# A change to a kernel

A Trainium2 kernel in raw Bass. Each change is traced through the code before it is run; then its result is given, and at the end why.

## The inputs

From the reference program:

~~~python
D_MODEL = 1024
BATCH = 1
SEQ = 512
DEPTH = 1
EPS = 1e-6
NEG_INF = -1e30
FORCE_SCORE = 1e4
N_BRANCH = 3
GMLP_WIDTH = 1024
GMLP_GROUPS = 4
GMLP_GROUP_DIM = GMLP_WIDTH // GMLP_GROUPS
GMLP_CHUNK = 128
NSA_HEADS = 16
NSA_KV_GROUPS = 4
NSA_HEAD_DIM = 64
NSA_HPG = NSA_HEADS // NSA_KV_GROUPS
NSA_Q_WIDTH = NSA_HEADS * NSA_HEAD_DIM
NSA_KV_WIDTH = NSA_KV_GROUPS * NSA_HEAD_DIM
CMP_BLOCK = 32
CMP_STRIDE = 16
CMP_HIDDEN = 256
SEL_BLOCK = 64
SEL_TOP_N = 16
WINDOW = 512
NSA_Q_CHUNK = 64
RNN_WIDTH = 1024
RNN_HEADS = 16
RNN_HEAD_DIM = RNN_WIDTH // RNN_HEADS
CONV_WIDTH = 4
LRU_C = 8.0
D_FF = -(-8 * D_MODEL // (3 * 256)) * 256
IN_SPLITS = (GMLP_WIDTH, GMLP_WIDTH, NSA_Q_WIDTH, 6 * NSA_KV_WIDTH, N_BRANCH * NSA_HEADS, RNN_WIDTH, RNN_WIDTH, N_BRANCH * D_MODEL)
D_IN = sum(IN_SPLITS)
DEPTH_2 = 2
HEAD_DIM = 64
N_HEADS_A = 8
N_HEADS_B = 8
N_KV_HEADS_B = 2
DILATED_BRANCHES = ((128, 1), (512, 4), (2048, 16))
WINDOW_B = 128
REL_BUCKETS = 32
RWKV_HEAD = 64
def setup_inputs(seed=0):
    out = dict(first_inputs(seed))
    for name, value in second_inputs(seed + 1).items():
        if name != "x":
            out[name + "_2"] = value
    return out
def setup_inputs(seed=0):
    import zlib
    import numpy as np
    out = dict(_drawn_inputs(seed))
    spreads = {}
    factors = {'gmlp_ln_b': 2.707,
     'nsa_pe_k': 8.0,
     'rnn_ba': 4.947,
     'rnn_bx': 3.595,
     'attn_sink_2': 8.0,
     'rk_gn_w_2': 2.744,
     'rk_gn_b_2': 6.57,
     'rk_w1_2': 6.127,
     'rk_w2_2': 5.954}
    for name, (base, spread) in spreads.items():
        noise = np.random.default_rng([zlib.crc32(name.encode()), seed]).standard_normal(out[name].shape)
        drawn = base * np.exp(spread * noise) if base else spread * noise
        out[name] = __import__('jax').numpy.asarray(drawn.astype(out[name].dtype))
    for name, factor in factors.items():
        out[name] = (out[name] * factor).astype(out[name].dtype)
    return out
~~~

## The kernel

This version passes the check below. Parts that the changes do not touch are left out, as marked.

~~~python
import math
import numpy as np
import concourse.bass as bass
from concourse import mybir
F32 = mybir.dt.float32
F32R = mybir.dt.float32r
BF16 = mybir.dt.bfloat16
ALU = mybir.AluOpType
ACT = mybir.ActivationFunctionType
AX = mybir.AxisListType
P = 128
S = 512
D = 1024
NB = D // P
QT = S // P
PIECE = 2048
UNIT = 1024
RING = 3
# ... lines 19 to 22 left out
NFF = DFF // P
HFF = NFF // 2
# ... lines 25 to 29 left out
CH = 64
# ... lines 31 to 40 left out
RAW = ("wk1", "wv1")
# ... lines 42 to 53 left out
PIECES, PIECE0, SPLIT, SPLIT0 = [], {}, [], {}
for _name, _total in STREAM:
    PIECE0[_name] = len(PIECES)
    if _name not in RAW:
        SPLIT0[_name] = len(SPLIT)
    for _a in range(0, _total, PIECE):
        if _name not in RAW:
            SPLIT += [(_name, len(PIECES), _b) for _b in range(0, min(PIECE, _total - _a), UNIT)]
        PIECES.append((_name, _a, min(PIECE, _total - _a)))
GROUP_OF = {n: i for i, names in enumerate(GROUPS) for n in names}
GROUP_END = [max(s for s, (n, _, _) in enumerate(SPLIT) if n in names) + 1 for names in GROUPS]
SEAMS = (("w_o", "w_fi0"), ("w_fo1", "w_a2"), ("w_ao", "w_m100"))
ENTRY = {}
for _, _name in SEAMS:
    ENTRY.update({SPLIT0[_name] - 1 + _j: _j for _j in range(3)})
ENTRY[SPLIT0["w_m110"]] = 1
# ... lines 70 to 80 stand in the diff
NVEC = sum(n for _, n in VECS)
class Signals:
    def __init__(self, nc):
        self.nc, self.sems, self.counts, self.values = nc, {}, {}, {}
# ... lines 85 to 91 left out
    def at(self, *event):
        if self.counting:
            return self.values.get(event)
        return self.values[event]
class Lane:
    def __init__(self, name, e, signals):
        self.name, self.e, self.signals, self.met, self.newest = name, e, signals, {}, None
    def wait_ge(self, mark):
        if mark is None or self.signals.counting:
            return
        sem, value = mark
        if self.met.get(sem.name, 0) < value:
            self.met[sem.name] = value
            self.e.wait_ge(sem, value)
    def up(self, name, *events, by=1):
        s = self.signals
        s.counts[name] = s.counts.get(name, 0) + by
        self.newest = (s.semaphore(name), s.counts[name])
        for event in events:
            s.values[event] = self.newest
        return self.newest[0], by
# ... lines 113 to 122 left out
def memory(nc, I, out):
    g = Core()
    g.I, g.out, g.sig = I, out, Signals(nc)
    g.at = g.sig.at
    base = -(-nc.sbuf_base // 64) * 64
    g.psum = [nc.alloc_psum_tensor(f"bank{i}", [P, 512], F32) for i in range(4)]
    g.psum_pair = nc.alloc_psum_tensor("banks4_5", [P, 1024], F32)[:, :]
    g.psum += [g.psum_pair[:, 0:512], g.psum_pair[:, 512:1024]]
    g.psum += [nc.alloc_psum_tensor(f"bank{i}", [P, 512], F32) for i in range(6, 8)]
    g.bank_of, g.bank_last, g.turn, g.rotating = {}, {}, 0, ROT
    def area(name, at, n, dtype=F32):
        assert at + n <= (nc.sbuf_usable_end - base) // 4, (name, at, n)
        return nc.alloc_sbuf_tensor_at(name, [P, n], dtype, offset=base + 4 * at)[:, :]
    def pair(name, at, n):
        return [area(f"{name}_hi", at, n, F32R), area(f"{name}_lo", at + n, n, F32R)]
    def three(ap, b):
        return ap.rearrange("p (a b) -> p a b", b=b)
# ... lines 140 to 143 left out
        t.name, t.weights, t.last, t.kt, t.nx, t.next = name, weights, weights[-1], kt, next_norm, next_weights
# ... lines 145 to 147 left out
    class Shelf:
        def __init__(self, name, at, size):
            self.ap, self.top, self.size = area(name, at, size), 0, size
        def take(self, n):
            a = self.ap[:, self.top:self.top + n]
            self.top += n
            assert self.top <= self.size, (self.top, self.size)
            return a
        def take3(self, a, b):
            return three(self.take(a * b), b)
# ... lines 158 to 161 left out
    W0 = SLOT0 + 6 * UNIT
    END = 53200
    g.ring = area("ring", RING0, RING * PIECE)
    g.slots = [g.ring[:, i * PIECE:(i + 1) * PIECE] for i in range(RING)]
    k = Shelf("consts", CONST0, n_const)
    g.vec_t = k.take(NVEC)
    g.vec, at = {}, 0
# ... lines 169 to 176 left out
    g.split = pair("weights", SLOT0, 3 * UNIT)
# ... lines 178 to 180 left out
    L.hs = pair("h", W0, NB * S)
# ... lines 182 to 238 left out
    high = [area(f"y_hi{j}", at, NB * S, F32R) for j, at in enumerate((W1 + 2 * NB * S, W1))]
    low = [area(f"y_lo{j}", at, NB * S, F32R) for j, at in enumerate([W0 + c * NB * S for c in (2, 3, 4)] + [W1 + NB * S])]
    L.ys = [[high[c % 2], low[c]] for c in range(4)]
    L.mg = L.ii
    a = Shelf("merge", gate_at, 3 * S)
    L.gt, L.tt = [a.take(S) for _ in range(2)], a.take(S)
    F = Core()
    g.F = F
    F.hs = pair("ffn_h", W0, NB * S)
    F.prs = pair("ffn_p", W0 + 2 * NB * S, HFF * S)
# ... lines 249 to 254 stand in the diff
    W2 = W0 + 2 * NB * S
    a = Shelf("attn", W2, 2 * NB * S + 6 * S + QT * S + QT * P + 16)
    A.qT, A.kT, A.kb = a.take3(NB, S), a.take3(4, S), a.take3(2, S)
    A.VA, A.VB = a.take3(QT, S), a.take3(QT, P)
    outs = W2 + a.top
# ... lines 260 to 262 left out
    a = Shelf("attn_late", W0, 2 * NB * S)
    late = [a.take3(QT, S) for _ in range(4)]
    a = Shelf("attn_heads", W2B, 2 * QT * S + (ATT_SLOTS - 12) * S + 3 * 2 * 8 * QT)
# ... lines 266 to 282 left out
        at = W0 + layer * 2 * NB * S
        M.hs = pair(f"mlp{layer}_h", at, NB * S)
# ... lines 285 to 301 left out
    R.raw = [a.take(S) for _ in range(3)]
# ... lines 303 to 322 left out
    R.sg, R.ta, R.kd = (a.take3(2, S) for _ in range(3))
# ... lines 324 to 346 left out
    R.ys = pair("rwkv_y", W0, NB * S)
    heads_at = W3 + 2 * NB * S
    R.apart = {"ro_unit0": pair("ro_unit0", heads_at + 1208 + S, UNIT), "ro_unit2": pair("ro_unit2", W3 + 4 * UNIT, UNIT),
               "ro_unit3": pair("ro_unit3", W3, UNIT)}
    R.sqs = [R.sq, R.KB[:, 1, :]]
    late_rates = area("last_gate", W0 + 3 * NB * S, 2 * S)
    R.gates = {NB - 2: R.kd, NB - 1: three(late_rates, S)}
    a = Shelf("rwkv_out", heads_at, 2 * D + QT * D)
# ... lines 355 to 360 stand in the diff
    M.t = outcome("mlp0_out", ("w_m200", "w_m201"), HMLP, "rwkv", "w_rr", M.out, M.gains, None, M.relu, R.hT)
    R.t = outcome("rwkv_out", ("w_ro",), NB, "mlp1", "w_m110", rwkv_out, rwkv_gains, g.M[1].hs, stage="rwkv_out")
    M = g.M[1]
    M.t = outcome("mlp1_out", ("w_m210", "w_m211"), HMLP, None, None, M.out, M.gains, None, M.relu)
    return g
def cols(parts, k):
    return [p[:, k * S:(k + 1) * S] for p in parts]
def bank(g, pe, key, i=None):
    if i is None:
        i = g.turn % g.rotating
        g.turn += 1
    if i in g.bank_last:
        pe.wait_ge(g.at("drained", g.bank_last[i]))
    g.bank_last[i] = key
    g.bank_of[key] = i
    return g.psum[i]
def filled(g, lane, key):
    lane.wait_ge(g.at("filled", key))
    return g.psum[g.bank_of[key]]
# ... lines 380 to 384 left out
def raw_unit(g, s):
    name, piece, off = SPLIT[s]
    return piece, g.slots[piece % RING][:, off:off + UNIT]
def halves(g, s):
    if s in ENTRY:
        return g.entry[ENTRY[s]]
    if s - SPLIT0["w_ro"] in APART:
        return g.R.apart[APART[s - SPLIT0["w_ro"]]]
    j = s % 3
    return [q[:, j * UNIT:(j + 1) * UNIT] for q in g.split]
# ... lines 395 to 403 stand in the diff
    act.wait_ge(g.at("landed", piece))
# ... lines 405 to 412 stand in the diff
    hi, lo = halves(g, s)
    lane.wait_ge(g.at("high", s))
    lane.e.tensor_tensor(lo, raw, hi.bitcast(F32), ALU.subtract).then_inc(*lane.up(f"{lane.name}_unit_low", ("low", s)))
# ... lines 416 to 418 left out
def gemm_steps(name, kt, blocks):
    last = GROUP_END[GROUP_OF[name]]
    for nb in blocks:
        late = []
        for n in range(nb * kt, (nb + 1) * kt):
            if n % 8 == 7 and SPLIT0[name] + n // 8 + 3 < last:
                if n < (nb + 1) * kt - 1:
                    yield "unit", SPLIT0[name] + n // 8 + 3
                else:
                    late = [("unit", SPLIT0[name] + n // 8 + 3)]
        yield "block", nb
        yield from late
def token_steps(name, sets):
    last = GROUP_END[GROUP_OF[name]]
# ... lines 433 to 440 left out
def pe_gemm(g, pe, name, kt, blocks, part, ready, reads=False, after=None):
    for nb in blocks:
        key = (name, nb)
        ps = bank(g, pe, key)
        for k in range(kt):
            n = nb * kt + k
            s = SPLIT0[name] + n // 8
            hi, lo = (q[:, (n % 8) * P:(n % 8 + 1) * P] for q in halves(g, s))
            xh, xl = part(nb, k)
            pe.wait_ge(g.at("high", s))
            pe.wait_ge(g.at("low", s))
            for event in ready(nb, k):
                pe.wait_ge(g.at(*event))
            pe.e.matmul(ps[:, :], hi, xh, start=k == 0, stop=False, skip_group_check=True)
            pe.e.matmul(ps[:, :], hi, xl, start=False, stop=False, skip_group_check=True)
            m = pe.e.matmul(ps[:, :], lo, xh, start=False, stop=k == kt - 1, skip_group_check=True)
            if k == kt - 1:
                m.then_inc(*pe.up("pe_block", ("filled", key)))
            elif n % 8 == 7 or (reads and nb == blocks[-1]):
                m.then_inc(*pe.up("pe_part"))
            if n % 8 == 7:
                pe.mark("unit_read", s)
            if reads and nb == blocks[-1]:
                pe.mark("read", name, k)
        if after:
            after(nb)
def pe_token_gemm(g, pe, name, sets, part, ready, begun=0):
    for n in range(sets):
# ... lines 469 to 472 left out
        for k in range(0 if n else begun, NB):
            s = SPLIT0[name] + (n * NB + k) // 2
            hi, lo = (q[:, (k % 2) * 512:(k % 2) * 512 + 512] for q in halves(g, s))
            pe.wait_ge(g.at("high", s))
            pe.wait_ge(g.at("low", s))
            for qt, ps in enumerate(banks):
                for event in ready(k, qt):
                    pe.wait_ge(g.at(*event))
                xh, xl = (p[:, qt * P:(qt + 1) * P] for p in part(k))
# ... lines 482 to 504 left out
def seam_steps(name, kt):
    last = SPLIT0[name] + kt - 1
# ... lines 507 to 518 left out
def pe_out_product(g, pe, ps, name, kt, n, k, q, part, ready, last):
    f = n * kt + k
    s = SPLIT0[name] + f // 2
    hi, lo = (w[:, half_of(f % 2)] for w in halves(g, s))
    xh, xl = (x[:, q * P:(q + 1) * P] for x in part(k))
    pe.wait_ge(g.at("high", s))
    pe.wait_ge(g.at("low", s))
    for event in ready(k):
# ... lines 527 to 551 left out
def pe_half_block(g, pe, t, nb, half):
    key, s, at = (t.next, nb), SPLIT0[t.next] + nb, 2 * P * half
    ps = g.psum[g.bank_of[key]] if half else bank(g, pe, key)
    pe.wait_ge(g.at("high", s))
    pe.wait_ge(g.at("low", s))
    for k in range(NB):
        hi, lo = (w[:, k * P:(k + 1) * P] for w in halves(g, s))
        xh, xl = (x[:, at:at + 2 * P] for x in cols(t.parts, k))
# ... lines 560 to 563 left out
        pe.e.matmul(out, hi, xh, start=k == 0, stop=False, skip_group_check=True)
        pe.e.matmul(out, hi, xl, start=False, stop=False, skip_group_check=True)
# ... lines 566 to 576 left out
    for nb in range(3):
        pe_half_block(g, pe, t, nb, 1)
def pe_out_gemm(g, pe, name, kt, part, ready, t=None):
    for n in range(2):
        banks = [bank(g, pe, (name, (n, q))) for q in range(QT)]
        late = LATE if t and n else 0
        for k, q in [(k, q) for k in range(kt - late) for q in range(QT)] + [(k, q) for q in range(QT) for k in range(kt - late, kt)]:
# ... lines 584 to 587 left out
            hi, lo = (w[:, half_of(f % 2)] for w in halves(g, s))
# ... lines 589 to 612 left out
        ps = bank(g, pe, ("turned", t.nx, q, c), banks[c])
# ... lines 614 to 626 left out
        src, dst = t.out[:, q, half_of(n)], t.junk[q % 2]
    else:
        src, dst = filled(g, act, (t.last, (n, q)))[:, :], t.out[:, q, half_of(n)]
    act.e.activation(dst, src, ACT.Square, accum_out=g.st[:, q, n:n + 1]).then_inc(*act.up("act_norm", ("squared", t.name, n, q)))
# ... lines 631 to 651 left out
        high_part(g, act, (t.nx, q, c), turned_block(g, act, t, q, c), [turned_part(t, p, q, c) for p in t.parts])
def dve_turned(g, dve, t, q, columns=(0, 1)):
    for c in columns:
        low_part(g, dve, (t.nx, q, c), turned_block(g, dve, t, q, c), [turned_part(t, p, q, c) for p in t.parts])
# ... lines 656 to 659 left out
    for what, i in steps:
# ... lines 661 to 676 left out
def act_out(g, act, t):
    for what, i in out_steps(t.last, t.kt, True):
# ... lines 679 to 682 left out
    units = list(first_units(t.next)) if t.next else []
# ... lines 684 to 700 left out
    ps = filled(g, dve, (t.last, (n, q)))
# ... lines 702 to 704 left out
def dve_out_gain(g, dve, t, n, q):
# ... lines 706 to 708 left out
    src = out if t.junk else filled(g, dve, (t.last, (n, q)))[:, :]
    events = () if t.junk else (("drained", (t.last, (n, q))),)
    dve.e.tensor_tensor(out, src, t.gain[:, half_of(n)], ALU.mult).then_inc(*dve.up("dve_drained", ("gained", t.name, n, q), *events))
# ... lines 712 to 715 left out
def dve_stream(g, dve, t, q):
# ... lines 717 to 722 left out
    dve.e.scalar_tensor_tensor(x, t.out[:, q, :], g.st[:, q, 4:5], x, ALU.mult, ALU.add).then_inc(
# ... lines 724 to 734 left out
    for what, i in steps:
# ... lines 736 to 754 left out
def dve_out(g, dve, t):
    for what, i in out_steps(t.last, t.kt, True):
# ... lines 757 to 764 left out
    units = list(first_units(t.next)) if t.next else []
# ... lines 766 to 783 left out
    for q in range(QT if t.junk else 0):
        out = t.out[:, q, half_of(0)]
        pool.wait_ge(g.at("squared", t.name, 0, q))
        pool.e.tensor_tensor(out, out, t.gain[:, half_of(0)], ALU.mult).then_inc(*pool.up("pool_gained", ("gained", t.name, 0, q)))
# ... lines 788 to 794 stand in the diff
def high_part(g, act, key, src, part):
    act.e.activation(part[0], src, ACT.Copy).then_inc(*act.up("act_part_high", ("part_high", key)))
def low_part(g, lane, key, src, part):
    lane.wait_ge(g.at("part_high", key))
    lane.e.tensor_tensor(part[1], src, part[0].bitcast(F32), ALU.subtract).then_inc(
        *lane.up(f"{lane.name}_part_low", ("part_low", key)))
def split_events(key):
    return ("part_high", key), ("part_low", key)
def drain_copy(g, lane, key, dst, src, *events, last=True):
    events = events + ((("drained", key),) if last else ())
    if lane.name == "act":
        return lane.e.activation(dst, src, ACT.Copy).then_inc(*lane.up("act_drained", *events))
    return lane.e.tensor_copy(dst, src).then_inc(*lane.up("dve_drained", *events))
def turns(nb):
    return "act" if nb % 2 else "dve"
def part_of(parts):
    return lambda nb, k: cols(parts, k)
def pe_first_products(g, pe, q):
    L, s = g.L1, SPLIT0["w_v"]
    ps = bank(g, pe, ("w_v", (0, q)))
    pe.wait_ge(g.at("high", s))
    pe.wait_ge(g.at("low", s))
    for part in ("part_high", "part_low"):
        pe.wait_ge(g.at(part, ("pre_mix", q, 0)))
    for k in range(2):
        hi, lo = (w[:, half_of(k)] for w in halves(g, s))
        xh, xl = (x[:, q * P:(q + 1) * P] for x in cols(L.hs, k))
# ... lines 822 to 825 left out
def pe_front(g, pe):
# ... lines 827 to 833 left out
    pe_token_gemm(g, pe, "w_v", 2, lambda k: cols(L.hs, k), lambda k, q: [(part, ("pre_mix", q, k // 4)) for part in ("part_high", "part_low")],
                  begun=2)
# ... lines 836 to 840 left out
        ps = bank(g, pe, ("mixed", fb))
# ... lines 842 to 847 left out
def act_front(g, act):
# ... lines 849 to 851 left out
    units = first_units("w_v")
# ... lines 853 to 865 left out
    for what, i in token_steps("w_v", 2):
# ... lines 867 to 873 left out
    for what, i in gemm_steps("w_u", NB, range(NB)):
# ... lines 875 to 888 left out
def dve_front(g, dve):
    L, st = g.L1, g.L1.st
    dve.wait_ge(g.at("first_gain"))
    units = first_units("w_v")
# ... lines 893 to 905 left out
    for what, i in token_steps("w_v", 2):
# ... lines 907 to 920 left out
    for what, i in gemm_steps("w_u", NB, range(NB)):
# ... lines 922 to 936 left out
        ps = filled(g, dve, ("mixed", fb))
# ... lines 938 to 949 left out
    for dst, src in ((g.vec_t, I["vecs"][:, :]), (g.tri, I["tri"][:, :]), (g.bd, I["bd"][:, :])):
        pool.e.dma_start(dst, src).then_inc(*pool.up("consts_landed", ("consts",), by=16))
    for dst, src in ((L.lng, I["ln_g"][0, :].partition_broadcast(P)), (L.lnb, I["ln_b"][0, :].partition_broadcast(P)),
                     (L.wsT, I["wsT"].rearrange("p (a b) -> p a b", b=P)),
                     (L.bsB, I["bs"][0, :].partition_broadcast(P).rearrange("p (a b) -> p a b", b=P))):
# ... lines 955 to 959 left out
def pe_nsa_in(g, pe):
# ... lines 961 to 963 left out
    ps = bank(g, pe, "gates")
    for event in split_events("gate_w"):
        pe.wait_ge(g.at(*event))
    for k in range(NB):
        xh, xl = cols(L.hs, k)
# ... lines 969 to 974 left out
    ps = bank(g, pe, "gates_t")
# ... lines 976 to 981 left out
    what, half = nb // 2, nb % 2
# ... lines 983 to 985 left out
        src = ps[64 * gi:64 * gi + 64, :]
# ... lines 987 to 996 left out
    for what, i in gemm_steps("w_q", NB, range(NB)):
# ... lines 998 to 1002 left out
    for dst, src in ((L.maskb, g.tri), (L.identb, g.ident)):
# ... lines 1004 to 1006 left out
    for what, i in gemm_steps("w_kv", NB, range(8)):
# ... lines 1008 to 1012 left out
    ps = filled(g, act, "gates_t")
# ... lines 1014 to 1019 left out
    for what, i in gemm_steps("w_q", NB, range(NB)):
# ... lines 1021 to 1026 left out
    for what, i in gemm_steps("w_kv", NB, range(8)):
# ... lines 1028 to 1044 left out
    for kind, (src, name) in enumerate(((L.kc2, "pe_k"), (L.vc2, "pe_v"))):
# ... lines 1046 to 1051 left out
    pairs = src.rearrange("p (n j e) -> p e j n", j=8, e=2)[:, 0]
# ... lines 1053 to 1071 left out
    ps = bank(g, pe, "kc")
# ... lines 1073 to 1077 left out
    for nb in range(NB):
# ... lines 1079 to 1083 left out
    ps = bank(g, pe, "vc")
# ... lines 1085 to 1092 left out
        ps = bank(g, pe, ("cmp", qt))
# ... lines 1094 to 1103 left out
        ps = filled(g, act, ("hid", c))
# ... lines 1105 to 1110 left out
    for what, i in token_steps("w_vt", 1):
# ... lines 1112 to 1117 left out
        key = ("w_vt", (0, qt))
# ... lines 1119 to 1124 left out
    ps = filled(g, dve, "kc")
# ... lines 1126 to 1134 left out
        ps = filled(g, dve, ("cmp", qt))
# ... lines 1136 to 1146 left out
    for what, i in token_steps("w_vt", 1):
# ... lines 1148 to 1153 left out
        key = ("w_vt", (0, qt))
# ... lines 1155 to 1176 left out
    at = 0
# ... lines 1178 to 1200 left out
    key = nsa_split(m)
# ... lines 1202 to 1204 left out
    key = nsa_split(m)
# ... lines 1206 to 1211 left out
        for event in split_events(("nsa_q", hh)) + split_events(("nsa_k", hh // 2, br)):
# ... lines 1213 to 1215 left out
    for qt, at in score_blocks(i):
        for ps in banks:
            end_of = at + (qt + 1) * P
            pe.e.matmul(ps[:, end_of - P:end_of], L.identb, L.maskb, start=at == 0, stop=False, skip_group_check=True)
    for qt, at in score_blocks(i):
# ... lines 1221 to 1228 left out
        for par, ps in enumerate(banks):
# ... lines 1230 to 1235 left out
        ps = bank(g, pe, ("pt", n, i, par))
        for kt, at in weight_blocks(i):
# ... lines 1238 to 1247 left out
    for kt, at in weight_blocks(i):
# ... lines 1249 to 1257 left out
        ps = bank(g, pe, ("cpt", hh, par))
# ... lines 1259 to 1295 left out
        ps = filled(g, act, ("score", n, i, par))
        act.wait_ge(g.at("maximum", n, par, SCORE_SETS[i][-1]))
        for qt, at in score_blocks(i):
# ... lines 1299 to 1305 left out
    key = ("pt", n, i, par)
# ... lines 1307 to 1310 left out
    key = ("cpt", hh, par)
# ... lines 1312 to 1336 left out
        ps = filled(g, dve, ("score", n, i, par))
        if n >= 3:
            dve.wait_ge(g.at("weights_read", n - 3))
        for qt, at in score_blocks(i):
# ... lines 1341 to 1397 left out
        ps = bank(g, pe, ("ri", nb, j))
# ... lines 1399 to 1416 left out
        at = j * NB + nb
# ... lines 1418 to 1437 left out
    for what, i in gemm_steps("w_rg", NB, range(NB)):
# ... lines 1439 to 1445 left out
    for what, i in gemm_steps("w_xr", NB, range(NB)):
# ... lines 1447 to 1457 left out
    for nb in (NB - 3, NB - 2):
# ... lines 1459 to 1463 left out
    for nb in range(NB):
# ... lines 1465 to 1523 left out
    for what, i in gemm_steps("w_rg", NB, range(NB)):
# ... lines 1525 to 1528 left out
    for what, i in gemm_steps("w_xr", NB, range(NB)):
# ... lines 1530 to 1544 left out
    for nb in (NB - 3, NB - 2):
# ... lines 1546 to 1587 left out
    key = (f"w_mb{c}", 2 * n)
# ... lines 1589 to 1592 left out
        for what, i in gemm_steps(f"w_mb{c}", NB, range(2 * NB)):
# ... lines 1594 to 1610 left out
def dve_weighed(g, dve, c, n):
    L = g.L1
    key = (f"w_mb{c}", 2 * n + 1)
    ps = filled(g, dve, key)
    dve.wait_ge(g.at("gate", c, n))
    dve.wait_ge(dve.newest)
    if c == 0:
        dve.e.tensor_tensor(L.mg[:, n, :], ps[:, :], L.gt[n % 2], ALU.mult).then_inc(
            *dve.up("dve_drained", ("drained", key), ("gate_read", c, n), ("merged", c, n)))
        return
    dve.e.tensor_tensor(L.tt, ps[:, :], L.gt[n % 2], ALU.mult).then_inc(*dve.up("dve_drained", ("drained", key), ("gate_read", c, n)))
    dve.wait_ge(dve.newest)
    dve.e.tensor_tensor(L.mg[:, n, :], L.mg[:, n, :], L.tt, ALU.add).then_inc(*dve.up("dve_merged", ("merged", c, n)))
# ... lines 1624 to 1629 left out
        for what, i in gemm_steps(f"w_mb{c}", NB, range(2 * NB)):
# ... lines 1631 to 1650 left out
def pool_merge(g, pool):
    L = g.L1
    pool.wait_ge(g.at("scan", NB - 1))
    pool.e.dma_start(g.x, g.I["x"].rearrange("(q p) d -> p q d", p=P)).then_inc(*pool.up("x_landed", ("x_again",), by=16))
    pool.wait_ge(g.at("read", "w_mb1", NB - 1))
# ... lines 1656 to 1718 stand in the diff
    A = g.A
    def after(nb):
        if nb == 4:
            pe.wait_ge(g.at("table_loaded"))
# ... lines 1723 to 1726 left out
    pe_gemm(g, pe, "w_a2", NB, range(3, 14), part_of(A.hs), lambda nb, k: (), after=after)
# ... lines 1728 to 1742 left out
def act_attn_in(g, act):
    A = g.A
    fence(g, act, "ffn")
    for what, i in gemm_steps("w_a2", NB, range(14)):
        if what == "unit":
            act_unit(g, act, i)
        elif turns(i) == "act":
            ps = filled(g, act, ("w_a2", i))
            if i < 8:
                act.e.activation(A.qT[:, i, :], ps[:, :], ACT.Copy, scale=0.125).then_inc(
# ... lines 1753 to 1765 left out
def dve_attn_in(g, dve):
    A = g.A
    fence(g, dve, "ffn")
    for what, i in gemm_steps("w_a2", NB, range(14)):
# ... lines 1770 to 1773 left out
        elif turns(i) == "dve":
            ps = filled(g, dve, ("w_a2", i))
            if i < 8:
                dve.e.tensor_scalar(A.qT[:, i, :], ps[:, :], 0.125, None, ALU.mult).then_inc(
                    *dve.up("dve_drained", ("drained", ("w_a2", i))))
# ... lines 1779 to 1782 left out
            for gi in range(2):
                for c in range(2):
                    drain_copy(g, dve, ("w_a2", i), A.kb[64 * c:64 * c + 64, gi, :], ps[64 * gi:64 * gi + 64, :],
                               last=gi == 1 and c == 1)
# ... lines 1787 to 2114 left out
EARLY = {"pe": (0, 1, 1, 1, 2, 3, 3, 3), "act": (1, 1, 2, 3, 5, 8, 8, 12), "dve": (0, 1, 1, 1, 2, 3, 5, 7)}
# ... lines 2116 to 3230 left out
def sp_scan(g, sp):
    R = g.R
    src = g.I["rk2"].rearrange("p (a n) -> p a n", a=4)
    def load(b, name, dst, a):
        sp.e.dma_start(dst[b % 2], src[:, a:a + 2, b * P:(b + 1) * P]).then_inc(*sp.up(f"{name}_landed{b % 2}", (name, b), by=16))
    sp.wait_ge(g.at("filled", ("w_rk", NB - 1)))
# ... lines 3237 to 3241 left out
    for b in range(2, NB):
        sp.wait_ge(g.at("wd_read", b - 2))
        load(b, "wd", R.wd, 0)
        if b >= 4:
            sp.wait_ge(g.at("wg_read", b - 4))
            load(b - 2, "wg", R.wg, 2)
    sp.wait_ge(g.at("wg_read", NB - 4))
    load(NB - 2, "wg", R.wg, 2)
    yield
    sp.wait_ge(g.at("wg_read", NB - 3))
    load(NB - 1, "wg", R.wg, 2)
def sp_program(g, sp):
    for q in range(QT):
        sp.e.dma_start(g.x[:, q, :], g.I["x"][q * P:(q + 1) * P, :]).then_inc(*sp.up(f"x_first_landed{q}", ("x_loaded", q), by=16))
# ... lines 3256 to 3276 stand in the diff
            next(gates, None)
        if 0 <= i - ro < RING:
            sp.wait_ge(g.at("advanced", NB - RING + i - ro))
        sp.e.dma_start(g.slots[i % RING][:, 0:n], g.I[name][:, a:a + n]).then_inc(*sp.up(f"weights_landed{i % RING}", ("landed", i), by=16))
    for q in range(QT):
        sp.wait_ge(g.at("stream_new", "mlp1_out", q))
        sp.e.dma_start(g.out[q * P:(q + 1) * P, :], g.x[:, q, :]).then_inc(*sp.up("out_stored", ("out",), by=16))
    sp.wait_ge(g.at("out"))
def program(nc, I, out):
    g = memory(nc, I, out)
    engines = (("pe", pe_program), ("act", act_program), ("dve", dve_program), ("pool", pool_program), ("sp", sp_program))
# ... lines 3288 to 3407 left out
~~~

## The check

Each version is built for the chip and then run in the instruction-level simulator with its race detector on. The run must end, and the outputs must be finite and agree with the reference within bounds. A version can fail by a data race, a semaphore race, a deadlock, NaN or inf, wrong values, a read of memory that it has not written, or a refusal by the build. The simulator fills memory that was never written with NaN and refuses most reads of bytes that still belong to an earlier tile.

## Change 1, to the kernel above

~~~diff
--- before.py
+++ after.py
@@ -70,11 +70,42 @@
 APART = {0: "ro_unit0", 2: "ro_unit2", 3: "ro_unit3", 7: "ro_unit2"}
 def ringed(s):
     return s not in ENTRY and s - SPLIT0["w_ro"] not in APART
-def before_in_ring(s):
-    s -= 3
-    while s >= 0 and not ringed(s):
-        s -= 3
-    return s
+OPERANDS = ("A11", "S2", "S1", "A12", "S3", "A22")
+AHEAD = 4
+WINO = {"w_fi0": range(3, HFF), "w_fi1": range(HFF)}
+SEQ, PLACE, FREED = {}, {}, {}
+def operand_order(pairs):
+    seq = []
+    for p in pairs:
+        for op in OPERANDS:
+            if op == "S1" and p != pairs[0]:
+                seq.append((p - 1, "S4"))
+            seq.append((p, op))
+    return seq + [(pairs[-1], "S4")]
+def wino_piece(piece):
+    name, a, _ = PIECES[piece]
+    return (name, a // PIECE) if name in WINO and a // PIECE in WINO[name] else None
+def slot_tables():
+    held = {}
+    for s, (name, piece, _) in enumerate(SPLIT):
+        if wino_piece(piece):
+            if s % 2 or wino_piece(piece)[1] != WINO[name][0]:
+                continue
+            SEQ[name], at, spare = operand_order(WINO[name]), 2 * (s % 3), -len(WINO[name]) * 3 % 6
+            PLACE[name] = []
+            for n, (p, op) in enumerate(SEQ[name]):
+                if op == "S1" and p != WINO[name][0] and spare:
+                    at, spare = at + 1, spare - 1
+                PLACE[name].append(at % 6)
+                FREED[(name, n)] = held.get(at % 6, ())
+                held[at % 6] = (("product", name, n),)
+                at += 1
+            assert not spare
+            continue
+        FREED[s] = tuple(dict.fromkeys(held.get(2 * (s % 3), ()) + held.get(2 * (s % 3) + 1, ())))
+        if ringed(s):
+            held[2 * (s % 3)] = held[2 * (s % 3) + 1] = (("unit_read", s),)
+slot_tables()
 VECS = [("conv_w", 32), ("conv_b", 8), ("rnn_ba", 8), ("rnn_bx", 8), ("rnn_lam", 8), ("pe_k", 16), ("pe_v", 16),
         ("mu_prev", 48), ("mu_next", 48), ("k_k", 8), ("k_a", 8), ("r_k", 8), ("gn_w", 8), ("gn_b", 8),
         ("w0", 16), ("a0", 16), ("rk_gain", 8)]
@@ -249,6 +280,19 @@
     a = Shelf("ffn", W0 + 2 * NB * S + 2 * HFF * S, END - W0 - 2 * NB * S - 2 * HFF * S)
     F.sg, F.px = ([a.take(S) for _ in range(2)] for _ in range(2))
     ffn_out, ffn_gains = a.take3(QT, D), a.take(2 * D)
+    F.raw3 = three(ffn_out[:, 0, :], S // 2)
+    F.T, F.raws, at = {}, {"T3": F.raw3}, W0 + 2 * NB * S + 2 * HFF * S + a.top
+    for name in ("T1", "T2", "T4"):
+        F.T[name] = [three(area(f"ffn_{name}_{part}", at + j * 1024, 1024, F32R), S // 2) for j, part in ((1, "hi"), (0, "lo"))]
+        F.raws[name] = three(area(f"ffn_{name}_raw", at, 1024), S // 2)
+        at += 2048
+    quarter = [three(p, S) for p in F.hs]
+    F.T.update({f"B{r + 1}{c + 1}": [p[:, 4 * r:4 * r + 4, 256 * c:256 * c + 256] for p in quarter] for r in range(2) for c in range(2)})
+    F.T["T3"] = F.T["B12"]
+    a = Shelf("ffn_parts", at, END - at)
+    F.s2 = a.take(512)
+    F.r, F.u2 = ([a.take(256) for _ in range(2)] for _ in range(2))
+    F.u3 = a.take(256)
     A = Core()
     g.A = A
     A.hs = pair("attn_h", W0, NB * S)
@@ -355,6 +399,7 @@
     rwkv_out, rwkv_gains = a.take3(QT, D), a.take(2 * D)
     L.t = outcome("merge", ("w_o",), NB, "pre_ffn", "w_fi0", by_tokens(L.yA), L.yB[:, 0:4, :].rearrange("p a b -> p (a b)"), F.hs,
                   stage="merge")
+    F.t_first = "pre_ffn"
     F.t = outcome("ffn", ("w_fo0", "w_fo1"), HFF, "attn", "w_a2", ffn_out, ffn_gains, A.hs, F.sg, stage="ffn")
     A.t = outcome("attn_out", ("w_ao",), NB, "mlp0", "w_m100", attn_out, attn_gains, g.M[0].hs, stage="attn_out")
     M = g.M[0]
@@ -395,9 +440,9 @@
 def entry_free(s):
     first = [SPLIT0[name] - 1 for _, name in SEAMS]
     b = NB - 1
+    fi1 = ("product", "w_fi1", len(SEQ["w_fi1"]) - 1)
     return {first[0]: (("read", "w_mb2", b),), first[0] + 1: (("read", "w_mb2", b),), first[0] + 2: (("merged", 2, b),),
-            first[1]: (("unit_read", first[0]),), first[1] + 1: (("unit_read", first[0] + 1),),
-            first[1] + 2: (("unit_read", first[0] + 2),),
+            first[1]: (fi1,), first[1] + 1: (fi1,), first[1] + 2: (fi1,),
             SPLIT0["w_m110"]: (("filled", ("o_gate", b, 1)), ("masked_products", b, 1), ("unit_added", b, 1), ("advanced", b - 1))}.get(s, ())
 def act_unit(g, act, s):
     piece, raw = raw_unit(g, s)
@@ -405,8 +450,8 @@
     if s in ENTRY:
         for event in entry_free(s):
             act.wait_ge(g.at(*event))
-    elif before_in_ring(s) >= 0:
-        act.wait_ge(g.at("unit_read", before_in_ring(s)))
+    for event in () if s in ENTRY else FREED.get(s, ()):
+        act.wait_ge(g.at(*event))
     act.e.activation(halves(g, s)[0], raw, ACT.Copy).then_inc(*act.up("act_unit_high", ("high", s)))
 def low_unit(g, lane, s):
     piece, raw = raw_unit(g, s)
@@ -788,7 +833,7 @@
 def first_part_copies(g, lane, t):
     for what, i in out_steps(t.weights[0], t.kt, False):
         if what == "unit":
-            act_unit(g, lane, i) if lane.name == "act" else low_unit(g, lane, i)
+            split_next(g, lane, i)
         elif turns(i[1]) == lane.name:
             key = (t.weights[0], i)
             drain_copy(g, lane, key, t.out[:, i[1], half_of(i[0])], filled(g, lane, key)[:, :], ("first_part", t.name, *i))
@@ -1656,63 +1701,309 @@
     pool_gains(g, pool, L.t)
     pool_out(g, pool, L.t)
     end(g, pool, "merge")
+MOVING = {"A11": "B11", "S2": "T2", "S1": "T1", "A12": "B21", "A22": "T4", "S3": "T3", "S4": "B22"}
+BANK = {"A11": "x", "A12": "x", "S2": "y", "S3": "y", "S1": "a", "S4": "a", "A22": "b"}
+def operand_halves(g, name, n):
+    at = PLACE[name][n] * 512
+    return [q[:, at:at + 512] for q in g.split]
+def operand_raw(g, name, p, op):
+    raw = g.slots[(PIECE0[name] + p) % RING]
+    return g.F.s2 if op == "S2" else raw[:, {"A11": 0, "S1": 0, "A12": 512, "S4": 512, "S3": 1024, "A22": 1536}[op]:][:, 0:512]
+def piece_split(i):
+    if not wino_piece(i):
+        return [(part, s) for s in range(len(SPLIT)) if SPLIT[s][1] == i for part in ("high", "low")]
+    name, p = wino_piece(i)
+    return [(part, (name, p, op)) for op in OPERANDS + ("S4",) for part in ("high", "low")]
+def act_operand(g, act, name, n):
+    p, op = SEQ[name][n]
+    if op in ("A11", "A12", "A22"):
+        act.wait_ge(g.at("landed", PIECE0[name] + p))
+    else:
+        act.wait_ge(g.at("sum", name, p, op))
+    for event in FREED[(name, n)]:
+        act.wait_ge(g.at(*event))
+    act.e.activation(operand_halves(g, name, n)[0], operand_raw(g, name, p, op), ACT.Copy).then_inc(
+        *act.up("act_unit_high", ("high", (name, p, op))))
+def dve_operand(g, dve, name, n):
+    p, op = SEQ[name][n]
+    hi, lo = operand_halves(g, name, n)
+    dve.wait_ge(g.at("high", (name, p, op)))
+    dve.e.tensor_tensor(lo, operand_raw(g, name, p, op), hi.bitcast(F32), ALU.subtract).then_inc(
+        *dve.up("dve_unit_low", ("low", (name, p, op))))
+def split_next(g, lane, s):
+    name, piece, _ = SPLIT[s]
+    first, split = (act_unit, act_operand) if lane.name == "act" else (low_unit, dve_operand)
+    if not wino_piece(piece):
+        first(g, lane, s)
+        return
+    n = 2 * (s - SPLIT0[name] - 2 * WINO[name][0])
+    for i in range(n, min(n + 2, AHEAD + (lane.name == "act"))):
+        split(g, lane, name, i)
+def split_ahead(g, lane, name, n):
+    seq = SEQ[name]
+    first, split = (act_unit, act_operand) if lane.name == "act" else (low_unit, dve_operand)
+    m = n + AHEAD + (lane.name == "act")
+    if m < len(seq):
+        split(g, lane, name, m)
+    elif (m - len(seq)) % 2:
+        first(g, lane, SPLIT0[name] + 2 * HFF + (m - len(seq)) // 2)
+def pool_sum(g, pool, name, p, op):
+    def raw(q):
+        return operand_raw(g, name, p, q)
+    i = PIECE0[name] + p
+    pool.wait_ge(g.at("landed", i))
+    if op == "S3":
+        pool.e.tensor_tensor(raw("S3"), raw("A11"), raw("S3"), ALU.subtract).then_inc(*pool.up("pool_sum", ("sum", name, p, op)))
+        return
+    before = wino_before(name, p)
+    if op == "S2" and before:
+        pool.wait_ge(g.at("low", before + ("S2",)))
+        pool.wait_ge(g.at("sum", *before, "S4"))
+    pool.wait_ge(g.at("sum", name, p, "S3" if op == "S2" else "S2"))
+    if op == "S1":
+        pool.wait_ge(g.at("high", (name, p, "A11")))
+        pool.wait_ge(g.at("low", (name, p, "A11")))
+        pool.e.tensor_tensor(raw("S1"), g.F.s2, raw("A11"), ALU.add).then_inc(*pool.up("pool_sum", ("sum", name, p, op)))
+        return
+    if op == "S4":
+        pool.wait_ge(g.at("high", (name, p, "A12")))
+        pool.wait_ge(g.at("low", (name, p, "A12")))
+        pool.e.tensor_tensor(raw("S4"), raw("A12"), g.F.s2, ALU.subtract).then_inc(*pool.up("pool_sum", ("sum", name, p, op)))
+        return
+    pool.e.tensor_tensor(g.F.s2, raw("A22"), raw("S3"), ALU.subtract).then_inc(*pool.up("pool_sum", ("sum", name, p, op)))
+def wino_before(name, p):
+    if p > WINO[name][0]:
+        return name, p - 1
+    return {"w_fi0": None, "w_fi1": ("w_fi0", HFF - 1)}[name]
+def pool_sums(g, pool, name):
+    for p in WINO[name]:
+        pool_sum(g, pool, name, p, "S3")
+        if p > WINO[name][0]:
+            pool_sum(g, pool, name, p - 1, "S4")
+        for op in ("S2", "S1"):
+            pool_sum(g, pool, name, p, op)
+    pool_sum(g, pool, name, WINO[name][-1], "S4")
+def pe_wino(g, pe, name):
+    F = g.F
+    last = WINO[name][-1]
+    for n, (p, op) in enumerate(SEQ[name]):
+        key, begun = (name, p, BANK[op]), op in ("A12", "S3", "S4")
+        ps = g.psum[g.bank_of[key]] if begun else bank(g, pe, key)
+        ps = ps[:, 0:256]
+        pe.wait_ge(g.at("high", (name, p, op)))
+        pe.wait_ge(g.at("low", (name, p, op)))
+        if MOVING[op] in ("T1", "T2", "T3", "T4"):
+            pe.wait_ge(g.at("turned_high", MOVING[op]))
+            pe.wait_ge(g.at("turned_low", MOVING[op]))
+        if begun:
+            pe.wait_ge(g.at({"A12": "r", "S3": "u2", "S4": "c22"}[op], name, p))
+        hi, lo = operand_halves(g, name, n)
+        xh, xl = F.T[MOVING[op]]
+        for k in range(4):
+            w = slice(k * P, k * P + P)
+            pe.e.matmul(ps, hi[:, w], xh[:, k, :], start=k == 0 and not begun, stop=False, skip_group_check=True)
+            pe.e.matmul(ps, hi[:, w], xl[:, k, :], start=False, stop=False, skip_group_check=True)
+            m = pe.e.matmul(ps, lo[:, w], xh[:, k, :], start=False, stop=k == 3, skip_group_check=True)
+        m.then_inc(*pe.up("pe_product", ("product", name, n), ("done", name, p, op)))
+def wino_bank(g, lane, name, p, op):
+    lane.wait_ge(g.at("done", name, p, op))
+    return g.psum[g.bank_of[(name, p, BANK[op])]][:, 0:256]
+def ffn_before(j, nb, n=2):
+    nb -= n
+    return (j, nb) if nb >= 0 else (j - 1, HFF + nb) if j else None
+def buffer_of(j, nb):
+    return (j * HFF + nb) % 2
 def pe_ffn(g, pe):
     F = g.F
-    pe_gemm(g, pe, "w_fi0", NB, range(3, 2 * HFF), part_of(F.hs), lambda nb, k: ())
+    pe_gemm(g, pe, "w_fi0", NB, range(3, 6), part_of(F.hs), lambda nb, k: ())
+    pe_wino(g, pe, "w_fi0")
     pe_out_gemm(g, pe, "w_fo0", HFF, lambda k: cols(F.prs, k), lambda k: split_events(("ffn", 0, k)))
     pe.mark("ffn_read", 0)
-    pe_gemm(g, pe, "w_fi1", NB, range(2 * HFF), part_of(F.hs), lambda nb, k: ())
+    pe_wino(g, pe, "w_fi1")
     pe_seam_gemm(g, pe, "w_fo1", HFF, lambda k: cols(F.prs, k), lambda k: split_events(("ffn", 1, k)), F.t)
+def act_silu(g, act, j, nb, src, at, *events):
+    if ffn_before(j, nb):
+        act.wait_ge(g.at("silu_read", *ffn_before(j, nb)))
+    act.e.activation(g.F.sg[buffer_of(j, nb)][:, at], src, ACT.Silu).then_inc(*act.up("act_silu", *events))
+def act_ffn_high(g, act, j, nb):
+    act.wait_ge(g.at("product_split", j, nb))
+    if j:
+        act.wait_ge(g.at("ffn_read", 0))
+    high_part(g, act, ("ffn", j, nb), g.F.px[buffer_of(j, nb)], cols(g.F.prs, nb))
+def act_turn_high(g, act, name, *events):
+    act.wait_ge(g.at("turned_raw", name))
+    for event in events:
+        act.wait_ge(g.at(*event))
+    act.e.activation(g.F.T[name][0], g.F.raws[name], ACT.Copy).then_inc(*act.up("act_part_high", ("turned_high", name)))
+def act_ffn_wino(g, act, j):
+    F, name = g.F, f"w_fi{j}"
+    for n, (p, op) in enumerate(SEQ[name] + [(None, None)] * 3):
+        before = SEQ[name][n - 1] if 0 < n <= len(SEQ[name]) else (None, None)
+        if before[1] == "A11":
+            q = before[0]
+            ps = wino_bank(g, act, name, q, "A11")
+            if q - 2 >= WINO[name][0]:
+                act.wait_ge(g.at("u3", name, q - 2))
+            elif j:
+                act.wait_ge(g.at("u3", "w_fi0", HFF - 1))
+            act.e.activation(F.r[q % 2], ps, ACT.Copy).then_inc(*act.up("act_first", ("r", name, q)))
+        if before[1] == "A12":
+            q = before[0]
+            act_silu(g, act, j, q, wino_bank(g, act, name, q, "A12"), slice(0, 256), ("silu_first", j, q), ("drained", (name, q, "x")))
+        if n < len(SEQ[name]):
+            split_ahead(g, act, name, n)
+        if n == len(SEQ[name]):
+            act_unit(g, act, SPLIT0[name] + 2 * HFF + 2)
+        if n >= 2 and n < len(SEQ[name]) + 2 and SEQ[name][n - 2][1] == "S4":
+            q = SEQ[name][n - 2][0]
+            act.wait_ge(g.at("c12", name, q))
+            act_silu(g, act, j, q, F.sg[buffer_of(j, q)][:, 256:512], slice(256, 512), ("silu", j, q))
+        if n >= 3 and SEQ[name][n - 3][1] == "S4":
+            act_ffn_high(g, act, j, SEQ[name][n - 3][0])
 def act_ffn(g, act):
     F = g.F
     fence(g, act, "merge")
-    for j in range(2):
-        name = f"w_fi{j}"
-        for what, i in gemm_steps(name, NB, range(2 * HFF)):
-            nb = i // 2
-            if what == "unit":
-                act_unit(g, act, i)
-            elif i % 2 == 0:
-                if j or nb >= 2:
-                    act.wait_ge(g.at("silu_read", *((j, nb - 2) if nb >= 2 else (j - 1, HFF - 2 + (nb + HFF) % 2))))
-                act.e.activation(F.sg[nb % 2], filled(g, act, (name, i))[:, :], ACT.Silu).then_inc(
-                    *act.up("act_silu", ("silu", j, nb), ("drained", (name, i))))
+    u = SPLIT0["w_fi0"]
+    for nb in range(3):
+        for i in (2 * nb, 2 * nb + 1):
+            if i % 2 == 0:
+                act_silu(g, act, 0, nb, filled(g, act, ("w_fi0", i))[:, :], slice(0, S), ("silu", 0, nb), ("drained", ("w_fi0", i)))
             else:
-                act.wait_ge(g.at("product", j, nb))
-                if j:
-                    act.wait_ge(g.at("ffn_read", 0))
-                high_part(g, act, ("ffn", j, nb), F.px[nb % 2], cols(F.prs, nb))
-        if j == 0:
-            first_part_copies(g, act, F.t)
+                act_ffn_high(g, act, 0, nb)
+            if i == 0:
+                act_turn_high(g, act, "T1")
+            if i == 1:
+                act_turn_high(g, act, "T2", ("unit_read", u))
+            if i == 3:
+                act_turn_high(g, act, "T4", ("unit_read", u + 1))
+            split_next(g, act, u + 3 + i)
+    act_turn_high(g, act, "T3", ("filled", ("w_fi0", 5)))
+    act_ffn_wino(g, act, 0)
+    first_part_copies(g, act, F.t)
+    act_ffn_wino(g, act, 1)
     act_seam(g, act, F.t, seam_steps("w_fo1", HFF))
     end(g, act, "ffn")
+def dve_ffn_free(g, dve, j, nb):
+    if ffn_before(j, nb):
+        for event in split_events(("ffn",) + ffn_before(j, nb)):
+            dve.wait_ge(g.at(*event))
+def dve_turn(g, dve, name, first, second, third=None, events=()):
+    F = g.F
+    raw = F.raws[name]
+    for event in events:
+        dve.wait_ge(g.at(*event))
+    (a, b), ops = first, (ALU.subtract, ALU.add, ALU.subtract)
+    for q, op in zip((b, second, third), ops):
+        if q is None:
+            continue
+        dve.e.tensor_tensor(raw, a, q, op).then_inc(*dve.up("dve_turned", ("turned_raw", name)))
+        dve.wait_ge(dve.newest)
+        a = raw
+def dve_turn_low(g, dve, name):
+    dve.wait_ge(g.at("turned_high", name))
+    hi, lo = g.F.T[name]
+    dve.e.tensor_tensor(lo, g.F.raws[name], hi.bitcast(F32), ALU.subtract).then_inc(*dve.up("dve_part_low", ("turned_low", name)))
+def dve_ffn_product(g, dve, j, nb):
+    sg, x = g.F.sg[buffer_of(j, nb)], g.F.px[buffer_of(j, nb)]
+    dve.wait_ge(g.at("silu", j, nb))
+    dve.wait_ge(g.at("silu_first", j, nb))
+    dve.wait_ge(g.at("c22", f"w_fi{j}", nb))
+    dve.e.tensor_tensor(x, x, sg, ALU.mult).then_inc(*dve.up("dve_drained", ("product_split", j, nb), ("silu_read", j, nb)))
+def dve_ffn_low(g, lane, j, nb):
+    low_part(g, lane, ("ffn", j, nb), g.F.px[buffer_of(j, nb)], cols(g.F.prs, nb))
+def dve_ffn_wino(g, dve, j):
+    F, name = g.F, f"w_fi{j}"
+    for n in range(len(SEQ[name]) + 4):
+        before = SEQ[name][n - 1] if 0 < n <= len(SEQ[name]) else (None, None)
+        q = before[0]
+        if before[1] == "S3":
+            ps = wino_bank(g, dve, name, q, "S3")
+            dve.wait_ge(g.at("r", name, q))
+            if wino_before(name, q):
+                dve.wait_ge(g.at("c21", *wino_before(name, q)))
+            dve.e.tensor_tensor(F.u3, ps, F.r[q % 2], ALU.add).then_inc(
+                *dve.up("dve_wino", ("u3", name, q), ("drained", (name, q, "y"))))
+            dve_ffn_free(g, dve, j, q)
+            ps = wino_bank(g, dve, name, q, "S1")
+            dve.wait_ge(g.at("u3", name, q))
+            dve.e.tensor_tensor(F.px[buffer_of(j, q)][:, 256:512], ps, F.u3, ALU.add).then_inc(*dve.up("dve_wino", ("c22", name, q)))
+        if before[1] == "A22":
+            ps = wino_bank(g, dve, name, q, "A22")
+            dve.e.tensor_tensor(F.px[buffer_of(j, q)][:, 0:256], ps, F.u3, ALU.add).then_inc(
+                *dve.up("dve_wino", ("c21", name, q), ("drained", (name, q, "b"))))
+        if before[1] == "S2":
+            ps = wino_bank(g, dve, name, q, "S2")
+            dve.wait_ge(g.at("r", name, q))
+            dve.e.tensor_tensor(F.u2[q % 2], ps, F.r[q % 2], ALU.add).then_inc(*dve.up("dve_wino", ("u2", name, q)))
+        if before[1] == "S4":
+            ps = wino_bank(g, dve, name, q, "S4")
+            if ffn_before(j, q):
+                dve.wait_ge(g.at("silu_read", *ffn_before(j, q)))
+            dve.wait_ge(g.at("u2", name, q))
+            dve.e.tensor_tensor(F.sg[buffer_of(j, q)][:, 256:512], ps, F.u2[q % 2], ALU.add).then_inc(
+                *dve.up("dve_wino", ("c12", name, q), ("drained", (name, q, "a"))))
+        if n < len(SEQ[name]):
+            split_ahead(g, dve, name, n)
+        if n == len(SEQ[name]):
+            low_unit(g, dve, SPLIT0[name] + 2 * HFF + 2)
+        if 3 <= n < len(SEQ[name]) + 3 and SEQ[name][n - 3][1] == "S4":
+            dve_ffn_product(g, dve, j, SEQ[name][n - 3][0])
+        if 4 <= n and SEQ[name][n - 4][1] == "S4":
+            dve_ffn_low(g, dve, j, SEQ[name][n - 4][0])
 def dve_ffn(g, dve):
     F = g.F
     fence(g, dve, "merge")
-    for j in range(2):
-        name = f"w_fi{j}"
-        for what, i in gemm_steps(name, NB, range(2 * HFF)):
-            nb = i // 2
-            if what == "unit":
-                low_unit(g, dve, i)
-            elif i % 2 == 1:
-                ps = filled(g, dve, (name, i))
-                dve.wait_ge(g.at("silu", j, nb))
-                if nb >= 2 or j:
-                    before = (j, nb - 2) if nb >= 2 else (j - 1, HFF - 2 + (nb + HFF) % 2)
-                    for event in split_events(("ffn",) + before):
-                        dve.wait_ge(g.at(*event))
-                dve.e.tensor_tensor(F.px[nb % 2], ps[:, :], F.sg[nb % 2], ALU.mult).then_inc(
-                    *dve.up("dve_drained", ("drained", (name, i)), ("product", j, nb), ("silu_read", j, nb)))
-                low_part(g, dve, ("ffn", j, nb), F.px[nb % 2], cols(F.prs, nb))
-        if j == 0:
-            first_part_copies(g, dve, F.t)
+    u, T = SPLIT0["w_fi0"], {name: [q.bitcast(F32) for q in pair] for name, pair in F.T.items()}
+    for q in range(QT):
+        for c in range(2):
+            for event in split_events((F.t_first, q, c)):
+                dve.wait_ge(g.at(*event))
+    dve_turn(g, dve, "T1", (T["B12"][0], T["B11"][0]), T["B12"][1], T["B11"][1])
+    split_next(g, dve, u + 3)
+    dve_turn(g, dve, "T2", (T["B22"][0], F.raws["T1"]), T["B22"][1])
+    for nb in range(3):
+        x = F.px[buffer_of(0, nb)]
+        if nb == 1:
+            dve_turn(g, dve, "T4", (T["B21"][0], F.raws["T2"]), T["B21"][1], events=(("unit_read", u),))
+        ps = filled(g, dve, ("w_fi0", 2 * nb + 1))
+        dve.wait_ge(g.at("silu", 0, nb))
+        dve_ffn_free(g, dve, 0, nb)
+        dve.e.tensor_tensor(x, ps[:, :], F.sg[buffer_of(0, nb)], ALU.mult).then_inc(
+            *dve.up("dve_drained", ("drained", ("w_fi0", 2 * nb + 1)), ("product_split", 0, nb), ("silu_read", 0, nb)))
+        if nb == 1:
+            dve_turn_low(g, dve, "T1")
+            dve_turn_low(g, dve, "T2")
+        dve_ffn_low(g, dve, 0, nb)
+        if nb < 2:
+            split_next(g, dve, u + 4 + 2 * nb)
+            split_next(g, dve, u + 5 + 2 * nb)
+        else:
+            split_next(g, dve, u + 8)
+        if nb == 1:
+            dve_turn_low(g, dve, "T4")
+    dve_turn_low(g, dve, "T3")
+    dve_ffn_wino(g, dve, 0)
+    first_part_copies(g, dve, F.t)
+    dve_ffn_wino(g, dve, 1)
     dve_seam(g, dve, F.t, seam_steps("w_fo1", HFF))
     end(g, dve, "ffn")
 def pool_ffn(g, pool):
     F = g.F
     fence(g, pool, "merge")
     pool_gains(g, pool, F.t)
+    hi, lo = ({name: F.T[name][j].bitcast(F32) for name in ("B12", "B22")} for j in range(2))
+    for q in range(QT):
+        for c in range(2):
+            for event in split_events((F.t_first, q, c)):
+                pool.wait_ge(g.at(*event))
+    a = hi["B22"]
+    for q, op in ((hi["B12"], ALU.subtract), (lo["B22"], ALU.add), (lo["B12"], ALU.subtract)):
+        pool.e.tensor_tensor(F.raw3, a, q, op).then_inc(*pool.up("pool_turned", ("turned_raw", "T3")))
+        pool.wait_ge(pool.newest)
+        a = F.raw3
+    pool.wait_ge(g.at("unit_read", SPLIT0["w_fi0"] + 1))
+    pool_sums(g, pool, "w_fi0")
+    pool_sums(g, pool, "w_fi1")
     pool_out(g, pool, F.t)
     end(g, pool, "ffn")
 def pe_attn_in(g, pe):
@@ -3256,21 +3547,16 @@
         if q == 0:
             sp.e.dma_start(g.L1.pre.next_gain, g.I["gains"][0, :].partition_broadcast(P)).then_inc(
                 *sp.up("first_gain_landed", ("first_gain",), by=16))
-    units = {}
-    for s, (_, piece, _) in enumerate(SPLIT):
-        units.setdefault(piece, []).append(s)
     order, ro = list(range(len(PIECES))), PIECE0["w_ro"]
     order[ro:ro + 5] = [ro, ro + 1, ro + 3, ro + 4, ro + 2]
     gates = sp_scan(g, sp)
     for i in order:
         name, a, n = PIECES[i]
         if i >= RING:
-            if i - RING in units:
-                for s in units[i - RING]:
-                    sp.wait_ge(g.at("high", s))
-                    sp.wait_ge(g.at("low", s))
-            else:
+            if PIECES[i - RING][0] in RAW:
                 sp.wait_ge(g.at("raw_read", i - RING))
+            for event in () if PIECES[i - RING][0] in RAW else piece_split(i - RING):
+                sp.wait_ge(g.at(*event))
         if i == ro:
             next(gates)
         if i == ro + 1:
~~~

### Trace

1. Hunks in order.
   - Tables: `before_in_ring` goes. `slot_tables` fills `SEQ`, `PLACE` and `FREED` over six 512-column half slots of `g.split`.
   - `memory`: adds T1, T2 and T4 (raw and lo share bytes), `raw3` in `ffn_out`, T3 over B12, and `s2`, `r`, `u2`, `u3`.
   - `entry_free`: the second seam now waits for the last `w_fi1` product.
   - `act_unit`: waits on `FREED`. `first_part_copies` calls `split_next`.
   - FFN: `pe_wino`, act and dve loops, and pool sums replace the plain gemm for `w_fi0` pieces 3..10 and `w_fi1` pieces 0..10.
   - `sp_program`: frees a ring slot through `piece_split`.

2. Algebra. Pool forms S3=A11−A21, S2=A22−S3, S1=S2+A11 and S4=A12−S2. The turns give T1=B12−B11, T2=B22−T1, T4=B21−T2 and T3=B22−B12. Bank x accumulates A11·B11+A12·B21=C11. `u2`=P6+r, and `u3` is bank y after S3, plus r. `c22`=P5+u3, `c21`=A22·T4+u3, and `c12`=(bank a after S4)+u2. These are the Winograd sums, so the values are right.

3. Could a product accumulate into a bank before its partial sum is read? `begun` waits on `{"A12": "r", "S3": "u2", "S4": "c22"}`, and each of those events is the read of the partial. S4 therefore cannot issue before dve has produced `c22`.

4. Could T3 overwrite B12 while it is still read? Act's T3 copy waits `("filled", ("w_fi0", 5))` and the final `turned_raw` T3. The T1 read of B12 ended before act's T1 copy. `MOVING` never names B12 afterwards, so nothing remains to collide.

5. Raw and lo bytes: T2 reads raw T1, and T4 reads raw T2, before `dve_turn_low` for T1 and T2 in the nb==1 trip. The lo writes are then in place over the same elements. `raw3` is read by dve after act's `turned_high`, long before `ffn_out` is written.

6. Is `px[0:256]` ready for `dve_ffn_product`, which does not wait on `c21`? It waits `silu`. Act waited `c12` before that, and `c12` has a later count on the same `dve_wino` semaphore than `c21`. The chain covers it. `u2` reuse two pairs on is covered through `r`, which follows act's `c12` wait. `u3` reuse waits the previous `c21`.

7. Pool in-place sums: S1 overwrites A11 after the `high` and `low` of A11. S4 does the same with A12. S2 overwrites `s2` after `low` of the previous S2 and the previous S4 sum. Operands are SBUF fp32, which GpSimd may access. W0 and the entry addresses are in lines left out, so the new space total cannot be formed.

8. Sizes for `slot_tables`: D_FF is 2816, so HFF=11. `w_fi0` has 22 blocks of 1024, giving 22 units in 11 pieces. `w_fo0` is addressed in `pe_out_gemm` by `f = n*kt+k`, `f//2`, so 22 half units give 11 units. Its final piece holds one unit. The stream order w_fi, w_fo follows from `SPLIT0[name] + 2 * HFF`; the `STREAM` lines themselves are left out.

9. Which unit does `if s % 2 or wino_piece(piece)[1] != WINO[name][0]` select? The earlier products (w_v, w_u, w_q, w_kv, w_vt and so on) have even unit counts by their printed shapes, so `w_fi0` starts even and its piece 3 is entered at its first unit. `w_fi1` starts 22+11=33 units later, an odd index b. Its first unit is skipped and the table is built at s=b+1.

10. Even case, `w_fi0`: start half slot 2(s%3), 56 operands, 56 mod 6=2. The following `w_fo0` unit 0 is s+16 and stands exactly at the end position. It waits the products len−6 and len−5. Act asks for it at n=len−4, so it can be met.

11. Odd case, `w_fi1`: start half slot A=2((b+1)%3). There are 77 operands and spare = −33 % 6 = 3, used at S1 of p=1, 2 and 3. Operand 75 lands at A+78, which is A. Operand 76 lands at A+79, which is A+1. Unit 0 of `w_fo1` is b+22, and 2((b+22)%3)=A. So its `FREED` is (product 75, product 76), the last A22 and the last S4, instead of products 71 and 72.

12. Does that only delay? The last operands are A11 69, S2 70, S4 of pair 9 at 71, S1 72, A12 73, S3 74, A22 75, S4 76.
    - Act, n=73: m=73+5=78, m−77=1 is odd, so `act_unit` of `w_fo1` unit 0 waits product 76.
    - Product 76 on PE: S4 waits `c22` of pair 10.
    - Dve, n=74: `before` is A12, with no work. Then m=74+4=78, odd remainder, so `low_unit` waits `("high", s)` of that same unit.
    - Dve, n=75: only here is `before` S3, where `u3` and `c22` of pair 10 are issued.
    Dve waits for act's high, act for product 76, PE for `c22`, and `c22` stands behind dve's own wait. That is a closed cycle, with no timing that avoids it.

13. Does the shifted start hang or race earlier? Operands 0 and 1 of `w_fi1` wait `unit_read` of b−2, and operands 2 and 3 that of b−1. Both units were split at earlier steps, and PE can read them without further act work. `held` is kept consistently, so no bytes are overwritten early. The shift is harmless until the end of `w_fi1`.

14. If an unseen count made `w_fi0` the odd one, its 56 operands also move the end by two half slots. `w_fo0` unit 0 would then meet the last S4 in the same cycle. The 11 units between make one of the two odd either way.

15. Remaining places: `piece_split` waits for the high and low of all seven operands before a refill, which covers S4's late raw read. `entry_free` of the second seam follows the last product, and act has also passed the last `c12`.

16. Weighing: arithmetic, bank order and buffer reuse hold. The certain fault is the three-way wait at the end of `w_fi1`, caused by taking parity of the global unit index for the first unit of a piece. The forecast is a deadlock. The residual doubt is the unseen `STREAM` totals, for instance a padded `w_fo0`.

Verdict before the run: it deadlocks (chance of passing: 10 in 100).

### Result

The version deadlocked.

~~~text
DeadlockException: Deadlock detected!
simulate(): machine quiescent with 43 timeline(s) still parked — deadlock:
  core 0 I-21554: parked on SemWait { wait: SyncWait { sync_type: semaphore, id: 111, ant_name: Some("pe_product"), wait_mode: sem_ge_imm, wait_value: Some(133), wait_reg: None }, receive_overhead_ns: 8 }
  core 0 I-25762: parked on SemWait { wait: SyncWait { sync_type: semaphore, id: 123, ant_name: Some("act_unit_high"), wait_mode: sem_ge_imm, wait_value: Some(259), wait_reg: None }, receive_overhead_ns: 7 }
  core 0 I-29139: parked on SemWait { wait: SyncWait { sync_type: semaphore, id: 121, ant_name: Some("act_norm"), wait_mode: sem_ge_imm, wait_value: Some(31), wait_reg: None }, receive_overhead_ns: 35 }
[cut]
~~~

## Trying a fix

Steps 11 and 12 found this: `pe_product` 133 is 56+77, the last `w_fi1` product, awaited at I-21554; `act_unit_high` 259 at I-25762 is likely dve's matching wait. The table must start at each piece's first unit, offset zero, whatever the global parity of `s`.

~~~diff
--- before.py
+++ after.py
@@ -88,7 +88,7 @@
 def slot_tables():
     held = {}
-    for s, (name, piece, _) in enumerate(SPLIT):
+    for s, (name, piece, off) in enumerate(SPLIT):
         if wino_piece(piece):
-            if s % 2 or wino_piece(piece)[1] != WINO[name][0]:
+            if off or wino_piece(piece)[1] != WINO[name][0]:
                 continue
             SEQ[name], at, spare = operand_order(WINO[name]), 2 * (s % 3), -len(WINO[name]) * 3 % 6
~~~

From b, 77 operands and 3 spares end 80 half slots on, where `w_fo1` unit 0 starts. Units 0, 1 and 2 then wait for products 71 and 72, 73 and 74, 75 and 76. None needs work behind its own wait. `w_fi1` operands 0 to 5 now wait for the last three `w_fo0` units, which PE reads independently. A second fault in the seam, unseen lines or values remains the main risk. Chance of passing: 85 in 100.

The patched version passed the check.

The run confirms that the start of the table was the fault: the three-way wait is gone and no second fault showed. It does not show the patched version on a chip. The patch cures the cycle and gives up no part of the change; the table is only placed two half slots earlier for `w_fi1`. The table starts once for each matrix, at the first unit of its first Winograd piece, and not at each piece as the try says. No other printed line takes a start from the parity of `s`. Attributing the 259 rested partly on left-out lines.

## Why change 1 failed

The deciding rule comes from the code: each lane runs its program in order, so a wait must not need a signal that stands behind another wait in the same circle.

Before the change, `before_in_ring` made a unit wait for the `unit_read` of an earlier ring unit, so no unit split waited for a Winograd product that needs dve's later sums.

A chip would hang too, since the waits are in the program (not run).

The trace in hindsight. Step 7 puts W0 in lines left out, but `W0 = SLOT0 + 6 * UNIT` is printed; it is SLOT0 that is not, so the space total still could not be formed. Steps 11 and 12 decided the case and hold. The failing run's wait value settles the doubt about the unseen `STREAM` totals, on which steps 8 and 9 rested. Step 14's alternative parity did not occur: its hang would stop at product 56. Step 13's remark that PE reads the earlier units without more act work rested partly on left-out lines; the run got past that point.

To carry over. When a slot table replaces a fixed rotation, run its start index and end slot for every matrix, including one that begins at an odd unit. Then check that no unit after the table waits for a product that needs work which stands, in any lane, behind a wait for that unit.
